# A change to a kernel

A Trainium2 kernel in raw Bass. Each change is traced through the code before it is run; then its result is given, and at the end why.

## The inputs

From the reference program:

~~~python
D_MODEL = 1024
BATCH = 1
SEQ = 512
DEPTH = 2
MIX_WIDTH = D_MODEL // 2
RET_HEADS = 4
RET_V_DIM = MIX_WIDTH // RET_HEADS
RET_QK_DIM = RET_V_DIM // 2
RET_CHUNK = 128
SC_WIDTH = MIX_WIDTH
SC_KERNEL = 3
CF_WIDTH = MIX_WIDTH
CF_KERNEL = 31
N_BRANCH = 3
D_FF = int(round(8 * D_MODEL / 3 / 256)) * 256
FFN_KERNEL = 3
ROPE_BASE = 10000.0
EPS = 1e-6
IN_SIZES = [RET_HEADS * RET_QK_DIM, RET_HEADS * RET_QK_DIM, MIX_WIDTH, MIX_WIDTH,
            SC_WIDTH, SC_WIDTH, SC_WIDTH, CF_WIDTH, CF_WIDTH, N_BRANCH * D_MODEL]
IN_WIDTH = sum(IN_SIZES)
CHUNK = 64
GM_WIDTH = 1024
GM_GROUPS = 4
GM_BLOCK = 128
MLA_HEADS = 8
MLA_NOPE = 128
MLA_ROPE = 64
MLA_VDIM = 128
MLA_QK_DIM = MLA_NOPE + MLA_ROPE
MLA_Q_RANK = 384
MLA_KV_RANK = 256
MLA_WIDTH = MLA_HEADS * MLA_VDIM
ROPE_THETA = 10000.0
Q_BLOCK = 128
LRU_WIDTH = 1280
LRU_BLOCKS = 16
LRU_BW = LRU_WIDTH // LRU_BLOCKS
LRU_C = 8.0
CONV_W = 4
N_IN = sum(IN_SIZES_2)
_drawn_inputs = setup_inputs
def setup_inputs(seed=0):
    out = dict(first_inputs(seed))
    for name, value in second_inputs(seed + 1).items():
        if name != "x":
            out[name + "_2"] = value
    return out
def setup_inputs(seed=0):
    import zlib
    import numpy as np
    out = dict(_drawn_inputs(seed))
    spreads = {}
    factors = {'cf_ln_b': 6.903,
     'pre_norm_g_2': 3.065,
     'gm_ln_g_2': 8.0,
     'gm_ln_b_2': 8.0,
     'gm_bs_2': 7.64,
     'mla_q_norm_g_2': 8.0,
     'mla_kv_norm_g_2': 8.0,
     'lru_conv_b_2': 22.772,
     'lru_b_a_2': 64.0,
     'lru_b_x_2': 64.0,
     'post_norm_g_2': 4.797}
    for name, (base, spread) in spreads.items():
        noise = np.random.default_rng([zlib.crc32(name.encode()), seed]).standard_normal(out[name].shape)
        drawn = base * np.exp(spread * noise) if base else spread * noise
        out[name] = __import__('jax').numpy.asarray(drawn.astype(out[name].dtype))
    for name, factor in factors.items():
        out[name] = (out[name] * factor).astype(out[name].dtype)
    return out
~~~

## The kernel

This version passes the check below. Parts that the changes do not touch are left out, as marked.

~~~python
from contextlib import ExitStack
import concourse.bass as bass
import numpy as np
from concourse import mybir
F32 = mybir.dt.float32
F32R = mybir.dt.float32r
ALU = mybir.AluOpType
ACT = mybir.ActivationFunctionType
AX_X = mybir.AxisListType.X
P = 128
S = 512
NT = S // P
EPS = 1e-6
MLA_SCALE = (128 + 64) ** -0.5
CH = 1024
D1 = {"q": 0, "k": 256, "v": 512, "g": 1024, "sb": 1536, "sc": 2048, "sx": 2560, "ca": 3072, "cb": 3584,
      "gate": 4096}
D2 = {"u": 0, "v": 1024, "za": 2048, "cq": 3072, "ckv": 3456, "kr": 3712, "zb": 3776, "xc": 4800, "zc": 6080,
      "gate": 7360}
NF = 22
def fm(name, arr, layer, ks, cols, row=0):
    return (name, [(arr, layer, row + k * P, P, cols) for k in ks])
def rng(a, n=P):
    return (a, a + n)
FAR = (((1, 0, 32),), ((-1, 64, 64), (1, 0, 64)), ((-1, 112, 16), (1, 0, 16)), ((-1, 64, 64), (1, 0, 64)), ((-1, 96, 32),))
def stacked(j):
    return j % 5 % 2 == 0
# ... lines 28 to 33 stand in the diff
        for c, n in WO:
            out.append((f"{L}/wo{c}{n}", [(w, l, (2 * c + i) * P, P, rng(512 * n, 512)) for i in range(2)]))
    for l in range(2):
        A = "w_in"
        def one(nm, base, j):
            out.append(fm(f"{l}/{nm}{j}", A, l, range(8), rng(base + j * P)))
# ... lines 40 to 68 left out
    for l in range(2):
        A, L = "w_in_2", l + 2
# ... lines 71 to 93 left out
        def proj(nm, w, nk, b):
            def gate(j):
                one(f"gate{nm}_", D2["gate"] + 1024 * b, j)
            def product(j):
                if nk == 8:
                    out.append(fm(f"{L}/pr{nm}_{j}", w, l, range(8), rng(j * P)))
                else:
                    out.append(fm(f"{L}/pr{nm}_{j}", w, l, range(5), rng(j * P)))
                    out.append(fm(f"{L}/pr{nm}_{j}+", w, l, range(5, 10), rng(j * P)))
# ... lines 103 to 105 left out
            for n, j in enumerate(PAIR_J[nm]):
                gate(j)
                gate(j + 1)
                product(2 * n)
                product(2 * n + 1)
            if nm == "b":
# ... lines 112 to 121 stand in the diff
            one("za", D2["za"], j)
        proj("a", "w_proj_a_2", 8, 0)
        for h in range(2):
            for j in range(5 * h, 5 * h + 5):
                one("xc", D2["xc"], j)
            one("zc", D2["zc"], 5 * h)
            for j in range(5 * h, 5 * h + 5):
                out.append((f"{L}/lru{j}", [(w, l, kind, j, "lru") for w in ("lru_w_a_2", "lru_w_x_2")
                                            for kind in ("own", "far")]))
                if j % 5 < 4:
                    one("zc", D2["zc"], j + 1)
# ... lines 133 to 135 left out
def width(chunk):
    return sum(P if p[4] == "lru" else p[4][1] - p[4][0] for p in chunk[1])
def vec_map(items):
    at, out = 0, {}
# ... lines 140 to 143 left out
V1, NV1 = vec_map([("scw", 12), ("cfw", 124), ("cfb", 4),
                   ("lng", 4), ("lnb", 4), ("fcw", 132)])
V2, NV2 = vec_map([("qg", 3), ("kvg", 2), ("cw", 40), ("cb", 10), ("ba", 10), ("bx", 10),
# ... lines 147 to 165 stand in the diff
    if c not in PART:
        return (("lo", c),)
    return ("sums", CHUNKS[c][0][:-2], 3), ("lo", c + 2)
SUMS_AT = {"b": (64, 65, 66, 55), "a": (46, 47, 48, 54), "c": (31, 28, 29, 30)}
def sums_free(name, q):
    L, nm, j = int(name[0]), name[6], int(name[8])
# ... lines 172 to 174 left out
    return {"b": ("done", ("ob", L, 7)), "a": ("gated", L, "b", 7), "c": c}[nm]
SLOT, FURTHER = CH + 64, 16
# ... lines 177 to 196 left out
class Signal:
    value = {}
    def __init__(self, sem, step=1):
        self.sem, self.step, self.n = sem, step, 0
    def up(self, *events):
        self.n += self.step
        for e in events:
            Signal.value[e] = (self.sem, self.n)
        return self.sem, self.step
def at(*event):
    return Signal.value.get(event, (None, 0))
# ... lines 208 to 211 left out
    def wait_ge(self, sem, value):
        pass
# ... lines 214 to 216 left out
    def wait_ge(self, sem, value):
        assert sem is not None and value > 0, "a wait for what nothing signals"
        if self.past.get(id(sem), 0) < value:
            self.past[id(sem)] = value
            self.e.wait_ge(sem, value)
class Banks:
    def __init__(self):
        self.turn, self.held, self.tile, self.of = 0, set(), [None] * 8, {}
    def take(self, key, hold=False):
        while self.turn in self.held:
            self.turn = (self.turn + 1) % 8
        b = self.turn
        self.turn = (b + 1) % 8
        if hold:
            self.held.add(b)
        before, self.tile[b], self.of[key] = self.tile[b], key, b
        return b, before
    def let_go(self, key):
        self.held.discard(self.of[key])
    def take_from(self, key, old, hold=False):
# ... lines 237 to 239 left out
        before, self.tile[b], self.of[key] = self.tile[b], key, b
# ... lines 241 to 247 left out
        for _ in range(n):
# ... lines 249 to 267 left out
    for L in (0, 1):
# ... lines 269 to 274 left out
    for L in (2, 3):
# ... lines 276 to 289 left out
def steps(L, b, n):
    after = [f"{L}/gate{b}_{PAIR_J[b][n + 1]}*{q}" for q in range(3)] if n + 1 < len(PAIR_J[b]) else \
# ... lines 292 to 296 left out
SUM_AT = {"q": (61, 32, 35), "k": (67, 38, 40), "ln": (62, 24, 28)}
# ... lines 298 to 310 left out
def build(nc, x_in, wst, vec, cst, tab, gmb, gains_in, out):
    ctx = ExitStack()
    with ctx:
        def sb(name, shape, dt):
            return ctx.enter_context(nc.sbuf_tensor(name, shape, dt))
        def sem(name):
            return ctx.enter_context(nc.semaphore(name))
# ... lines 318 to 328 left out
        wl = sb("wl", [P, NSP * CH], F32R)
# ... lines 330 to 332 left out
        half, eps = sm[:, 144:152], sm[:, 152:153]
        views = {}
        zeros = nc.alloc_sbuf_tensor_at("zeros", [P, P], F32, offset=base + 4 * 50 * S)[:, :]
        def view(kind, dt, col, n):
            name = f"{kind}{col}_{n}"
            if name not in views:
                views[name] = nc.alloc_sbuf_tensor_at(name, [P, n], dt, offset=base + 4 * col)[:, :]
            return views[name]
        def F(i, n=1):
            return view("f", F32, i * S, n * S)
        def R(i):
            return view("h", F32R, 0, 16 * S)[:, i * S:(i + 1) * S] if i < 16 else view("r", F32R, i * S, S)
        def pair(hi, lo, n):
            return [(R(hi + k), R(lo + k)) for k in range(n)]
        def xt(t, n):
            return X[:, (2 * t + n) * S:(2 * t + n + 1) * S]
# ... lines 349 to 365 left out
        def mixed(m, lo, dt=F32R):
            name = f"mixed{m}{lo}{'f' if dt == F32 else ''}"
            if name not in views:
                col = NB * S + PLACE[m] + lo * CH
                views[name] = nc.alloc_sbuf_tensor_at(name, [P, CH], dt, offset=base + 4 * col)[:, :]
            return views[name]
        def quarter(hf, a):
            t = slice(256 * hf, 256 * hf + 256)
            return [(R(4 * a + k)[:, t], R(8 + 4 * a + k)[:, t]) for k in range(4)]
        def h_quarter(lo, hf, a):
            h = view("h", F32R, 0, 16 * S)[:, (8 * lo + 4 * a) * S:(8 * lo + 4 * a + 4) * S].bitcast(F32)
            return h.rearrange("p (k s) -> p k s", k=4)[:, :, 256 * hf:256 * hf + 256]
        def combined(m):
# ... lines 379 to 384 stand in the diff
            return [raw[:, (r + q // 2) % NRAW, (S if q else 0):(2 * S if q else S)], t] if q < 3 else [t]
        def stat(t):
# ... lines 387 to 394 left out
        def split_at(c):
            if c in KEPT:
                return tuple(view("r", F32R, i * S, CH) for i in KEPT[c])
            n = RING[c] % NSP * SLOT + (FURTHER if c in PART or CHUNKS[c][0] in IN_HALVES else 0)
            m = RING[c] % NSP * CH
            return wh[:, n:n + CH], wl[:, m:m + CH]
# ... lines 401 to 406 left out
        def vec1(L, name, n=0):
            return vt[:, L % 2, V1[name] + n:]
        def vec2(L, name, n=0):
            return vt[:, L % 2, V2[name] + n:]
        s_raw = [sem(f"s_raw{i}") for i in range(NRAW)]
        s_out = sem("s_out")
        group_done = Signal(sem("s_group_done"))
        hi_cut, lo_cut = (Signal(sem(n)) for n in ("s_hi_cut", "s_lo_cut"))
        act_tile, act_hi, act_square = (Signal(sem(n)) for n in ("s_act_tile", "s_act_hi", "s_act_square"))
        dve_tile, dve_lo, dve_tap, dve_col = (Signal(sem(n)) for n in ("s_dve_tile", "s_dve_lo", "s_dve_tap",
                                                                       "s_dve_col"))
        pool_tile, pool_sum, pool_col = (Signal(sem(n)) for n in ("s_pool_tile", "s_pool_sum", "s_pool_col"))
        signals = [group_done, hi_cut, lo_cut, act_tile, act_hi, act_square, dve_tile, dve_lo, dve_tap,
                   dve_col, pool_tile, pool_sum, pool_col]
# ... lines 421 to 426 stand in the diff
            if name not in loads:
                loads[name] = sem(f"s_{name}")
            Signal.value[("landed", name)] = (loads[name], 16)
            return loads[name], 16
        def lru_tmp(j):
            return F(52 + j % 2), F(66 + j % 3), F(54 + j % 2), F(64 + j % 2)
        banks = Banks()
        def bank(key):
            return ps[:, banks.of[key], :]
        def tensor(e, w):
            def take(key, hold=False):
                b, before = banks.take(key, hold)
                if before is not None:
                    w.wait_ge(*at("free", before))
                return ps[:, b, :]
            def take_from(key, old, hold=False):
                b, before = banks.take_from(key, old, hold)
                w.wait_ge(*at("free", before))
# ... lines 445 to 447 left out
            def three(o, ah, al, bh, bl, start, stop):
                mm(o, ah, bh, start, False)
                mm(o, ah, bl, False, False)
                return mm(o, al, bh, False, stop)
            def weights(name):
                c = NAME[name]
                w.wait_ge(*at("hi", c))
                w.wait_ge(*at("lo", c))
                return split_at(c)
# ... lines 457 to 466 left out
            def slot(name):
                for step in BESIDE.get(NAME[name], ()):
                    small_step(*step)
# ... lines 470 to 526 left out
            def rows_by(B, t, n, ks, xs, h, l, cols, last_k, closes=None):
                ts = slice(t * P, (t + 1) * P)
# ... lines 529 to 531 left out
                ends = (("done", ("y", B, t, n)),) if ks[-1] == last_k else ()
# ... lines 533 to 549 left out
            def boundary(B, xs):
                def rows(ts):
# ... lines 552 to 582 left out
            def after(B, order):
# ... lines 584 to 589 left out
            def gate_proj(L, b, g, p, ys, ready):
# ... lines 591 to 594 left out
                for j in range(8):
# ... lines 596 to 606 left out
                    closes = (("closed", NAME[name]),) if j % 2 else ()
                    last.then_inc(*group_done.up(("done", key), *closes))
# ... lines 609 to 616 left out
            def two_tiles(L, name, between):
                c = NAME[f"{name}*0"]
                first, second, third = (take((name, i)) for i in "abc")
                product(first, name, 0, 0, quarter(0, 0), True).then_inc(*group_done.up(("done", (name, "p1"))))
                for m in "1643":
                    w.wait_ge(*at("mixed_lo", L, m))
                product(second, name, 0, 1, combined("1"), True).then_inc(*group_done.up(("done", (name, "n5")), ("closed", c)))
                product(third, name, 1, 0, quarter(0, 1), True, True).then_inc(*group_done.up(("done", (name, "p2"))))
                w.wait_ge(*at("copied", name, "p1"))
                product(first, name, 1, 1, combined("6")).then_inc(*group_done.up(("done", (name, "u2")), ("closed", c + 1)))
                w.wait_ge(*at("copied", name, "n5"))
                product(second, name, 2, 0, combined("4"), False, True).then_inc(*group_done.up(("done", (name, "p3"))))
                between(0)
                w.wait_ge(*at("copied", name, "u2"))
                product(first, name, 2, 1, combined("3")).then_inc(*group_done.up(("done", (name, "u3")), ("closed", c + 2)))
                between(1)
                w.wait_ge(*at("copied", name, "u3"))
# ... lines 634 to 639 stand in the diff
                    key, n = ("pr", L, b, j), 8 if len(ys) == 8 else 5
                    for k0 in range(ks[0] - ks[0] % n, ks[-1] + 1, n):
                        name = f"{L}/pr{b}_{j}" + ("+" if k0 else "")
                        h, l = weights(name)
                        o = take(key) if ks[0] == 0 and k0 == 0 else bank(key)
# ... lines 645 to 649 left out
                        ends = (("done", key),) if part[-1] == len(ys) - 1 else ()
                        ends += (("closed", NAME[name]),) if part[-1] == k0 + n - 1 else ()
                        if ends:
                            last.then_inc(*group_done.up(*ends))
                whole = range(len(ys))
                cut = len(ys) // 2
# ... lines 656 to 661 stand in the diff
                for n, j in enumerate(PAIR_J[b]):
                    two_tiles(L, f"{L}/gate{b}_{j}", lambda i: some(2 * n + (i > 1), (whole[:cut], whole[cut:], whole)[i]))
                if b == "b":
# ... lines 665 to 667 left out
            def mixer1(L):
# ... lines 669 to 676 left out
                for c in range(4):
                    slot(f"{L}/v{c}")
                    h, l = weights(f"{L}/v{c}")
                    for t in range(NT):
                        ts = slice(t * P, (t + 1) * P)
# ... lines 682 to 685 left out
                        if c == 3:
                            closes = (("closed", NAME[f"{L}/v3"]),) if t == NT - 1 else ()
                            last.then_inc(*group_done.up(("done", ("v", L, t)), *closes))
                        elif t == NT - 1:
                            last.then_inc(*group_done.up(("closed", NAME[f"{L}/v{c}"])))
# ... lines 691 to 729 left out
            def mixer2(L):
# ... lines 731 to 736 left out
                for p in range(2):
                    slot(f"{L}/qr{p}")
                    h, l = weights(f"{L}/qr{p}")
                    for j in range(2):
# ... lines 741 to 744 left out
                        closes = (("closed", NAME[f"{L}/qr{p}"]),) if j else ()
                        last.then_inc(*group_done.up(("done", ("qr", L, 2 * p + j)), *closes))
                for n in range(2):
                    h, l = weights(f"{L}/vb{n}")
                    for t in range(NT):
                        o = take(("vb", L, n, t))
                        ts = slice(t * P, (t + 1) * P)
# ... lines 752 to 755 left out
                        closes = (("closed", NAME[f"{L}/vb{n}"]),) if t == NT - 1 else ()
# ... lines 757 to 782 left out
                def turn(h):
                    for a, ms in enumerate(((0,), (1,), (2, 3))):
# ... lines 785 to 791 left out
                        last.then_inc(*group_done.up(("done", ("pt", L, h, a))))
                def values(h):
                    o = take(("ob", L, h))
                    for a in range(3):
                        w.wait_ge(*at("turned", L, h, a))
                    for t in range(NT):
                        w.wait_ge(*at("vb", L, h // 4, t))
                        last = mm(o[:, t * P:S], F(47 + 4 * (h // 4) + t)[:, (h % 4) * P:(h % 4 + 1) * P],
                                  prob(h % 2)[:, TRI[t]:TRI[t] + S - t * P], t == 0, t == NT - 1)
                    last.then_inc(*group_done.up(("done", ("ob", L, h))))
                def last_gate(some):
# ... lines 803 to 807 left out
                    if some[-1] == 7:
                        last.then_inc(*group_done.up(("done", name), ("closed", NAME[name])))
                heads(0)
                scores(0)
                for h in range(8):
# ... lines 813 to 816 left out
                    if h:
                        values(h - 1)
                    turn(h)
                    if h < 7:
                        scores(h + 1)
# ... lines 822 to 843 stand in the diff
                for j in range(8):
                    if j < 7:
                        for nm in ("u", "za"):
                            tile(f"{L}/{nm}{j + 1}", xs)
                    for m in (j, j + 1) if j % 2 == 0 else ():
                        o = take(("mix", L, m))
                        w.wait_ge(*at("masked", L))
                        for b in range(NT):
# ... lines 852 to 854 left out
                        last.then_inc(*group_done.up(("done", ("mix", L, m))))
                gate_proj2(L, "a", pair(16, 24, 8), ("a_lo", L))
                for hf in range(2):
# ... lines 858 to 860 left out
                    for j in range(5 * hf, 5 * hf + 5):
# ... lines 862 to 864 left out
                        for c, key in ((0, "ra"), (2 * P, "ri")):
# ... lines 866 to 873 left out
                            closes = (("closed", NAME[f"{L}/lru{j}"]),) if key == "ri" else ()
                            last.then_inc(*group_done.up(("done", (key, L, j)), *closes))
# ... lines 876 to 888 left out
            after(0, ("e0", "e1", "t2", "e2", "t3", "e3"))
# ... lines 890 to 894 left out
        def scalar(e, w):
            cut_at = [0]
            def cut(upto):
# ... lines 898 to 905 stand in the diff
                    elif RING[c] >= NSP:
                        w.wait_ge(*at("closed", RING_AT[RING[c] - NSP]))
                    h, _ = split_at(c)
                    if c not in PART:
                        e.copy(h[:, 0:WIDTH[c]], sources(c)[0]).then_inc(*hi_cut.up(("hi", c)))
                        continue
                    for i, f in enumerate(sources(c)):
                        if i or PART[c] == 3:
                            w.wait_ge(*at("sums", CHUNKS[c][0][:-2], PART[c]))
                        e.copy(h[:, i * S:(i + 1) * S], f).then_inc(*hi_cut.up(("hi", c, i)))
            def slot(name):
                cut(NAME[name] + LA)
                for step in BESIDE.get(NAME[name], ()):
                    small_step(*step)
            def small_step(what, L=None, i=None, j=None):
                if what == "tap" and i == 30:
                    w.wait_ge(*at("glu", L, j))
                    w.wait_ge(*at("landed", f"vec{L}"))
                    e.activation(F(20 + j), F(16 + j), ACT.Identity, bias=vec1(L, "cfb", j)[:, 0:1],
                                 scale=vec1(L, "cfw", 31 * j + 30)[:, 0:1]).then_inc(*act_tile.up(("tap", L, 30, j)))
                elif what == "ret_norm":
                    rs = small(2 + i % 2)
                    w.wait_ge(*at("r_shift", L, i))
                    for n in range(NT):
                        ts = slice(n * P, (n + 1) * P)
                        e.activation(F(40 + i)[:, ts], bank(("o", L, i))[:, ts], ACT.Identity, bias=rs[:, 4 + n:5 + n],
                                     scale=rs[:, n:n + 1]).then_inc(*act_tile.up(("r_norm", L, i, n), ("free", ("o", L, i))))
# ... lines 933 to 941 left out
                elif what in ("ln_split", "ln_split2"):
                    second = what[8:]
                    acc, hi, _ = SUM_AT["ln"]
# ... lines 945 to 951 left out
                elif what == "n_split":
                    acc, hi, _ = SUM_AT[i]
# ... lines 954 to 962 left out
                elif what == "n_squares":
                    tiles, acc, tmp, D = ((47, 48, 49), 61, (62, 63), 384) if i == "q" else ((50, 51), 67, (68,), 256)
# ... lines 965 to 1000 left out
            def copied(key, dst, event, *more):
                w.wait_ge(*at("done", key))
                for x in more:
                    w.wait_ge(*x)
                e.copy(dst, bank(key)).then_inc(*act_tile.up(event, ("free", key)))
# ... lines 1006 to 1052 left out
            def gate_sigmoid(L, b, j):
                key = f"{L}/gate{b}_{j}"
                w.wait_ge(*at("done", key))
                w.wait_ge(*at(*gate_free(L, b, j)))
                e.activation(gate_at(L, b, j), bank(key), ACT.Sigmoid).then_inc(
                    *act_tile.up(("gate", L, b, j), ("free", key)))
# ... lines 1059 to 1073 left out
                e.copy(dst, bank((name, i))[:, halves(0)]).then_inc(*act_tile.up(("copied", name, what)))
# ... lines 1075 to 1214 left out
            def mixer2(L):
# ... lines 1216 to 1293 left out
                def turn(h):
                    for a, c in ((1, 384), (2, 384)):
                        key = ("pt", L, h, a)
                        w.wait_ge(*at("done", key))
                        if h > 1:
                            w.wait_ge(*at("done", ("ob", L, h - 2)))
                        e.copy(prob(h % 2)[:, TRI[a]:TRI[a] + c], bank(key)[:, 0:c]).then_inc(
                            *act_tile.up(("turned", L, h, a), ("free", key)))
                heads(0)
                scores(0)
                for h in range(8):
# ... lines 1305 to 1310 left out
                    turn(h)
                    if h < 7:
                        scores(h + 1)
# ... lines 1314 to 1327 stand in the diff
                for j in range(8):
                    if j < 7:
                        for nm in ("u", "za"):
# ... lines 1331 to 1336 left out
                    e.activation(q2, bank(key), ACT.Sigmoid).then_inc(*act_tile.up(("za_gate", L, j)))
# ... lines 1338 to 1342 left out
                for hf in range(2):
                    for t in range(5):
# ... lines 1345 to 1352 left out
                        e.activation(F(16 + t), bank(key), ACT.Identity, bias=vec2(L, "cb", j)[:, 0:1],
                                     scale=vec2(L, "cw", 4 * j + 3)[:, 0:1]).then_inc(*act_tile.up(("xc_tap", L, j, 0)))
# ... lines 1355 to 1429 left out
        def vector(e, w):
# ... lines 1431 to 1449 left out
                        e.tensor_copy(l[0:64, :, 1, :], h[0:64, :, 1, :]).then_inc(*lo_cut.up(("lo", c)))
# ... lines 1451 to 1453 left out
            def slot(name):
                cut(NAME[name] + LA)
                for step in BESIDE.get(NAME[name], ()):
                    small_step(*step)
# ... lines 1458 to 1463 left out
            def small_step(what, L=None, i=None, j=None):
# ... lines 1465 to 1499 left out
                elif what in ("ln_split", "ln_split2"):
                    second = what[8:]
                    acc, hi, lo = SUM_AT["ln"]
                    lo_part(F(acc), R(hi), R(lo), at("ln_hi" + second, L), ("ln_lo" + second, L))
                elif what == "n_split":
                    acc, hi, lo = SUM_AT[i]
# ... lines 1506 to 1657 left out
            def gated(L, b, j):
# ... lines 1659 to 1663 left out
                events = (("gated", L, b, j), ("sum", L, b, j)) if begins else (("prod", L, b, j),)
                e.tensor_tensor(F(M + j) if begins else q, q, bank(key), ALU.mult).then_inc(
                    *dve_tile.up(("free", key), *events))
# ... lines 1667 to 1831 left out
            def mixer2(L):
# ... lines 1833 to 1836 left out
                def after():
# ... lines 1838 to 1937 left out
                def turn(h):
                    key = ("pt", L, h, 0)
                    w.wait_ge(*at("done", key))
                    if h > 1:
                        w.wait_ge(*at("done", ("ob", L, h - 2)))
                    e.tensor_copy(prob(h % 2)[:, TRI[0]:TRI[0] + S], bank(key)).then_inc(
                        *dve_tile.up(("turned", L, h, 0), ("free", key)))
                def values(h):
                    key, z = ("ob", L, h), F(ZB_AT[h])
                    w.wait_ge(*at("done", key))
                    w.wait_ge(*at("z_silu", L, h))
                    e.scalar_tensor_tensor(out=z, in0=z, scalar=0.5, in1=bank(key), op0=ALU.mult, op1=ALU.mult).then_inc(
                        *dve_tile.up(("b_out", L, h), ("free", key)))
# ... lines 1951 to 1954 left out
                for h in range(8):
# ... lines 1956 to 1959 left out
                    if h:
                        values(h - 1)
                    turn(h)
# ... lines 1963 to 1968 left out
                values(7)
                b_lo(7)
# ... lines 1971 to 1979 stand in the diff
                for j in range(8):
                    if j < 7:
# ... lines 1982 to 1984 left out
                    bs = F(45)[:, g * P:(g + 1) * P].unsqueeze(1).to_broadcast([P, NT, P])
                    w.wait_ge(*at("done", key))
                    w.wait_ge(*at("landed", f"ws{L - 2}1"))
                    if j > 2:
                        w.wait_ge(*at("a_hi", L, j - 3))
                    e.tensor_tensor(q[:, :].rearrange("p (b i) -> p b i", b=NT),
                                    bank(key)[:, :].rearrange("p (b i) -> p b i", b=NT), bs, ALU.add).then_inc(
                        *dve_tile.up(("mixed", L, j), ("free", key)))
# ... lines 1993 to 2090 left out
        def gpsimd(e, w):
# ... lines 2092 to 2095 left out
            def small_step(what, L=None, i=None, j=None):
# ... lines 2097 to 2105 left out
                elif what == "ln_sum":
                    acc = F(62)
# ... lines 2108 to 2121 left out
                elif what == "n_squares":
                    acc, tmp = (61, (62, 63)) if i == "q" else (67, (68,))
# ... lines 2124 to 2163 left out
            def sums(name):
                r, t = RAW_OF[NAME[f"{name}*0"]], [F(i) for i in SUMS_AT[name[6]]]
                one, two = raw[:, r % NRAW, :], raw[:, (r + 1) % NRAW, :]
                w.wait_ge(s_raw[r % NRAW], 16 * (r // NRAW + 1))
                w.wait_ge(s_raw[(r + 1) % NRAW], 16 * ((r + 1) // NRAW + 1))
                for q, (a, b) in enumerate(((one[:, 0:S], two[:, 0:S]), (t[0], two[:, S:2 * S]), (two[:, 0:S], two[:, S:2 * S]),
                                            (t[1], one[:, S:2 * S]))):
                    w.wait_ge(*at(*sums_free(name, q)))
                    if q in (1, 3):
                        w.wait_ge(*at("sums", name, q // 2))
                    e.tensor_tensor(t[q], a, b, ALU.add).then_inc(*pool_tile.up(("sums", name, q)))
# ... lines 2175 to 2180 left out
            def mix(L, B):
                A, N = mixed("3", 0, F32), mixed("3", 1, F32)
# ... lines 2183 to 2206 left out
            def add_gated(L, b, js=range(8)):
                M = 48 if L < 2 else 56
                before = {1: 0, 2: 1, "a": "b", "c": "a"}[b]
                for j in js:
                    w.wait_ge(*at("prod", L, b, j))
                    w.wait_ge(*at("sum", L, before, j))
                    events = (("gated", L, b, j), ("sum", L, b, j)) + ((("merged", L, j),) if b in (2, "c") else ())
                    e.tensor_tensor(F(M + j), F(M + j), gate_at(L, b, j), ALU.add).then_inc(*pool_sum.up(*events))
            def mixer1(L):
                if L:
                    w.wait_ge(*at("done", ("y", 2, 3, 1)))
                for i in range(2):
                    e.dma_start(F(52 + i), tab[:, i * S:(i + 1) * S]).then_inc(*landed(f"{('cos', 'sin')[i]}{L}"))
                for h in range(4):
                    e.dma_start(F(54 + h), tab[:, (2 + h) * S:(3 + h) * S]).then_inc(*landed(f"dec{L}{h}"))
                n = NV2 if L else NV
                e.dma_start(vt[:, 1 - L, 0:n], vec[L + 1][:, 0:n]).then_inc(*landed(f"vec{L + 1}"))
# ... lines 2224 to 2239 left out
            def mixer2(L):
                w.wait_ge(*at("done", ("y", L + 2, 3, 1)))
                w.wait_ge(*at("done", ("tr", L + 2, 3, 1)))
                for i in range(2):
                    e.dma_start(F(59 + i), tab[:, i * S:(i + 1) * S]).then_inc(*landed(f"{('cos', 'sin')[i]}{L}"))
                if L == 2:
                    e.dma_start(vt[:, 1, 0:NV2], vec[3][:, 0:NV2]).then_inc(*landed("vec3"))
                save_rows(L + 2)
                small_step("n_squares", L, "q")
                small_step("n_squares", L, "k")
# ... lines 2250 to 2262 stand in the diff
                for j in range(8):
                    q, q2 = F(49 + j % 3), F(52 + j % 2)
                    w.wait_ge(*at("u_mix", L, j))
                    w.wait_ge(*at("za_silu", L, j))
                    e.tensor_tensor(q, q, q2, ALU.mult).then_inc(*pool_tile.up(("a_prod", L, j)))
                for b in "ac":
                    for j in PAIR_J[b]:
                        sums(f"{L}/gate{b}_{j}")
# ... lines 2271 to 2280 left out
        def sync(e, w):
            def rows_in(i):
                e.dma_start(X[:, 2 * i * S:(2 * i + 2) * S], x_in[:, 2 * i * S:(2 * i + 2) * S]).then_inc(*landed(f"x{i}"))
            rows_in(0)
            rows_in(1)
            e.dma_start(ct[:, :], cst).then_inc(*landed("cst"))
# ... lines 2287 to 2300 left out
            def far(L, j):
# ... lines 2302 to 2305 left out
                for g in range(times):
                    dst, row = R(37 + t + (0 if stacked(j) else 10 * g)), tall * g
                    for d, r, n in FAR[t]:
                        last = (g, d) == (times - 1, FAR[t][-1][0])
                        e.dma_start(dst[row:row + n, :].bitcast(F32), R((21, 26)[g % 2] + t + d)[r:r + n, :].bitcast(F32)).then_inc(
                            *far_done[t].up(*((("far", L, j),) if last else ())))
                        row += n
            for c in range(len(RAWS)):
                if c >= NRAW:
                    for event in released(c - NRAW):
                        w.wait_ge(*at(*event))
# ... lines 2317 to 2322 left out
                e.dma_start(raw[:, c % NRAW, 0:width(RAWS[c])], wst[c, :, 0:width(RAWS[c])]).then_inc(s_raw[c % NRAW], 16)
# ... lines 2324 to 2326 left out
                if c == NRAW - 1:
                    e.dma_start(vt[:, 0, :], vec[0]).then_inc(*landed("vec0"))
            for t in range(NT):
# ... lines 2330 to 2332 left out
            w.wait_ge(s_out, 32 * NT)
        programs = ((tensor, nc.tensor), (scalar, nc.scalar), (vector, nc.vector), (gpsimd, nc.gpsimd), (sync, nc.sync))
        for program, _ in programs:
            program(Dry(), DryWaits())
        for s in signals:
            s.n = 0
        banks.__init__()
# ... lines 2340 to 2346 stand in the diff
        d = np.zeros((2, 1280, 1280), np.float32)
        for b in range(16):
            d[:, 80 * b:80 * b + 80, 80 * b:80 * b + 80] = a[w][:, b]
        dense[w] = d
    for n, (_, pieces) in enumerate(chunks):
        c = 0
        for p in pieces:
            if p[4] == "lru":
                w, l, kind, j, _ = p
                of = dense[w][l][:, j * P:(j + 1) * P]
                rows = [of[j * P:(j + 1) * P]]
                if kind == "far":
                    rows = [of[(j + d) * P + r:(j + d) * P + r + m] for d, r, m in FAR[j % 5]] * (4 if stacked(j) else 1)
# ... lines 2360 to 2392 left out
def pack_gains(a):
    out = np.zeros((7, P, 4 * S), np.float32)
    after = [None] + [a[n][l] for l in range(2) for n in ("norm_mix_post", "norm_ffn_post")] + list(a["post_norm_g_2"])
    before = [a[n][l] for l in range(2) for n in ("norm_mix_pre", "norm_ffn_pre")] + list(a["pre_norm_g_2"]) + [None]
# ... lines 2397 to 2411 left out
    return np.eye(P, dtype=np.float32), t.reshape(P, 6 * S)
# ... lines 2413 to 2433 left out
~~~

## The check

Each version is built for the chip and then run in the instruction-level simulator with its race detector on. The run must end, and the outputs must be finite and agree with the reference within bounds. A version can fail by a data race, a semaphore race, a deadlock, NaN or inf, wrong values, a read of memory that it has not written, or a refusal by the build. The simulator fills memory that was never written with NaN and refuses most reads of bytes that still belong to an earlier tile.

## Change 1, to the kernel above

~~~diff
--- before.py
+++ after.py
@@ -28,6 +28,9 @@
 AHEAD = {0: 1, 1: 1, 2: 1}
 PAIR_J = {"b": (3, 5), "a": (2, 4, 6), "c": (2, 4, 6)}
 WO = [(c, n) for c in range(4) for n in range(2)]
+VA_READ = [(0, 0), (0, 1), (0, 2), (0, 3), (1, 2), (1, 3)]
+def va_rows(L, n, c):
+    return (f"{L}/va{n}_{c}", [("w_in_2", L - 2, (2 * c + i) * P, P, rng(D2["v"] + 512 * n, 512)) for i in range(2)])
 def plan():
     out = []
     def output(L, w, l):
@@ -112,10 +115,8 @@
                 gate(7)
             for j in range(2 * len(PAIR_J[nm]), 8):
                 product(j)
-        for n in range(2):
-            for c in range(4):
-                out.append((f"{L}/va{n}_{c}", [(A, l, (2 * c + i) * P, P, rng(D2["v"] + 512 * n, 512))
-                                               for i in range(2)]))
+        for n, c in VA_READ:
+            out.append(va_rows(L, n, c))
         proj("b", "w_proj_b_2", 8, 1)
         for j in range(8):
             one("u", D2["u"], j)
@@ -147,19 +148,26 @@
                    ("lam", 10)])
 NV = max(NV1, NV2)
 RAWS = plan()
+STORED = RAWS + [va_rows(L, 1, c) for L in (2, 3) for c in range(2)]
+ROW_OF = {name: r for r, (name, _) in enumerate(STORED)}
+VA_SUMS = {"va0_3": (1, 2), "va1_3": (3, 4)}
+VA_SUM_AT = {1: (36, 38), 2: (40, 42), 3: (56, 58), 4: (40, 42)}
 PAIRS = [f"{L}/gate{nm}_{j}" for L in (2, 3) for nm in "bac" for j in PAIR_J[nm]]
 def places():
     out, r = [], 0
     while r < len(RAWS):
         name = RAWS[r][0]
         out += [(f"{name}*{q}", r, q) for q in range(4)] if name in PAIRS else [(name, r, None)]
+        for m in VA_SUMS.get(name[2:], ()):
+            out += [(f"{name[0]}/vs{m}_{c}", None, m) for c in range(2)]
         r += 2 if name in PAIRS else 1
     return out
 CHUNKS = places()
 NAME = {name: c for c, (name, _, _) in enumerate(CHUNKS)}
 RAW_OF = [r for _, r, _ in CHUNKS]
-PART = {c: q for c, (_, _, q) in enumerate(CHUNKS) if q is not None}
-WIDTH = [width(RAWS[r]) if q is None else CH // 2 if q == 3 else CH for _, r, q in CHUNKS]
+PART = {c: q for c, (_, r, q) in enumerate(CHUNKS) if r is not None and q is not None}
+VA_SUM = {c: VA_SUM_AT[m][int(name[-1])] for c, (name, r, m) in enumerate(CHUNKS) if r is None}
+WIDTH = [CH if r is None else width(RAWS[r]) if q is None else CH // 2 if q == 3 else CH for _, r, q in CHUNKS]
 NRAW, NSP, LA = 4, 4, 2
 def released(r):
     c = RAW_OF.index(r) if r in RAW_OF else RAW_OF.index(r - 1)
@@ -379,6 +387,8 @@
             return [tuple(mixed(m, lo)[:, 256 * k:256 * k + 256] for lo in range(2)) for k in range(4)]
         def sources(c):
             r, q = RAW_OF[c], PART.get(c)
+            if c in VA_SUM:
+                return [F(VA_SUM[c], 2)]
             if q is None:
                 return [raw[:, r % NRAW, 0:WIDTH[c]]]
             t = F(SUMS_AT[CHUNKS[c][0][6]][q])
@@ -421,6 +431,8 @@
         swap_done = [Signal(sem(f"s_swap{r}"), 16) for r in range(5)]
         spread_done = {r: Signal(sem(f"s_spread{r}"), 16) for r in (0, 2)}
         far_done = [Signal(sem(f"s_far{t}"), 16) for t in range(5)]
+        va_sum = {(m, c): Signal(sem(f"s_va_sum{m}_{c}"), 16) for m in (1, 2, 3) for c in range(2)}
+        signals += list(va_sum.values())
         signals += swap_done + list(spread_done.values()) + far_done
         loads = {}
         def landed(name):
@@ -634,6 +646,35 @@
                 product(first, name, 3, 0, quarter(1, 1), False, True).then_inc(
                     *group_done.up(("done", (name, "c21")), ("closed", c + 3)))
                 between(2)
+            def va_product(L, acc, rows, chunks, what, xs, start=False, stop=False, after=None):
+                names = [f"{L}/{rows}{c}" for c in chunks]
+                keys = [("va", L, acc, t) for t in range(2)]
+                if start:
+                    for key in keys:
+                        take(key)
+                def half(n, t):
+                    h, l = split_at(NAME[names[n]])
+                    if after and n == 0:
+                        w.wait_ge(*at("copied", "va", L, after, t))
+                    for i in range(2):
+                        k, ts = 2 * n + i, slice(t * P, (t + 1) * P)
+                        last = three(bank(keys[t]), xs[k][0][:, ts], xs[k][1][:, ts], h[:, i * S:(i + 1) * S],
+                                     l[:, i * S:(i + 1) * S], start and k == 0, stop and k == 3)
+                    ends = (("done", ("va", L, what, t)),) if n else ()
+                    ends += (("closed", NAME[names[n]]),) if t else ()
+                    if ends:
+                        last.then_inc(*group_done.up(*ends))
+                if what == "u3":
+                    for name in names:
+                        weights(name)
+                    for t in range(2):
+                        for n in range(2):
+                            half(n, t)
+                    return
+                for n in range(2):
+                    weights(names[n])
+                    for t in range(2):
+                        half(n, t)
             def gate_proj2(L, b, ys, ready):
                 xs = pair(0, 8, 8)
                 def some(j, ks, halved=False):
@@ -656,6 +697,7 @@
                 if b == "b":
                     banks.let_go(f"{L}/gateb_1")
                     banks.let_go(f"{L}/gateb_2")
+                    banks.turn = banks.of["va", L, "c", 0]
                 else:
                     for j in range(2):
                         tile(f"{L}/gate{b}_{j}", xs)
@@ -822,22 +864,14 @@
                     else:
                         last_gate(range(6, 8))
                 values(7)
-                for n in range(2):
-                    o = [take(("va", L, n, t)) for t in range(NT)]
-                    for c in range(4):
-                        name = f"{L}/va{n}_{c}"
-                        h, l = weights(name)
-                        for t in range(NT):
-                            ts = slice(t * P, (t + 1) * P)
-                            for i in range(2):
-                                k = 2 * c + i
-                                last = three(o[t], R(k)[:, ts], R(8 + k)[:, ts], h[:, i * S:(i + 1) * S],
-                                             l[:, i * S:(i + 1) * S], k == 0, k == 7)
-                            closes = (("closed", NAME[name]),) if t == NT - 1 else ()
-                            if c == 3:
-                                last.then_inc(*group_done.up(("done", ("va", L, n, t)), *closes))
-                            elif closes:
-                                last.then_inc(*group_done.up(*closes))
+                va_product(L, "a", "va0_", (0, 1), "p1", quarter(0, 0), True)
+                va_product(L, "c", "va0_", (2, 3), "p2", quarter(0, 1), True, True)
+                w.wait_ge(*at("mixed_lo", L, "3"))
+                va_product(L, "b", "vs1_", (0, 1), "n5", combined("1"), True)
+                va_product(L, "a", "vs2_", (0, 1), "u2", combined("6"), after="p1")
+                va_product(L, "b", "va1_", (2, 3), "p3", combined("4"), False, True, after="n5")
+                va_product(L, "a", "vs3_", (0, 1), "u3", combined("3"), after="u2")
+                va_product(L, "a", "vs4_", (0, 1), "c21", quarter(1, 1), False, True, after="u3")
                 gate_proj2(L, "b", pair(16, 24, 8), ("b_lo", L))
                 for nm in ("u", "za"):
                     tile(f"{L}/{nm}0", xs)
@@ -898,8 +932,10 @@
                 while cut_at[0] <= min(upto, len(CHUNKS) - 1):
                     c = cut_at[0]
                     cut_at[0] += 1
-                    r = RAW_OF[c] + PART.get(c, 0) // 2
-                    if PART.get(c) != 3:
+                    if c in VA_SUM:
+                        w.wait_ge(*at("va_summed", CHUNKS[c][0]))
+                    elif PART.get(c) != 3:
+                        r = RAW_OF[c] + PART.get(c, 0) // 2
                         w.wait_ge(s_raw[r % NRAW], 16 * (r // NRAW + 1))
                     if c in KEPT:
                         w.wait_ge(*at(*KEPT_FROM[c]))
@@ -1314,14 +1350,36 @@
                     else:
                         gate_head(7)
                 b_hi(7)
-                for n in range(2):
-                    for c in range(4):
-                        slot(f"{L}/va{n}_{c}")
-                    for t in range(NT):
-                        copied(("va", L, n, t), F(32 + 2 * t, 2)[:, n * S:(n + 1) * S], ("va", L, n, t))
-                    if n == 0:
-                        gate_sigmoid(L, "b", 1)
-                        gate_sigmoid(L, "b", 2)
+                def va_kept(acc, what, t, dst, *events):
+                    w.wait_ge(*at("done", ("va", L, what, t)))
+                    e.copy(F(dst), bank(("va", L, acc, t))).then_inc(*act_tile.up(("copied", "va", L, what, t), *events))
+                slot(f"{L}/va0_0")
+                slot(f"{L}/va0_1")
+                gate_sigmoid(L, "b", 1)
+                gate_sigmoid(L, "b", 2)
+                slot(f"{L}/va0_2")
+                for t in range(2):
+                    va_kept("a", "p1", t, 32 + 2 * t)
+                slot(f"{L}/va0_3")
+                slot(f"{L}/vs1_0")
+                slot(f"{L}/vs1_1")
+                for t in range(2):
+                    va_kept("b", "n5", t, 37 + 2 * t)
+                slot(f"{L}/vs2_0")
+                slot(f"{L}/vs2_1")
+                for t in range(2):
+                    va_kept("a", "u2", t, 33 + 2 * t)
+                slot(f"{L}/va1_2")
+                slot(f"{L}/va1_3")
+                slot(f"{L}/vs3_0")
+                slot(f"{L}/vs3_1")
+                for t in range(2):
+                    va_kept("a", "u3", t, 36 + 2 * t)
+                slot(f"{L}/vs4_0")
+                slot(f"{L}/vs4_1")
+                for t in range(2):
+                    w.wait_ge(*at("va", L, 1, 2 + t))
+                    va_kept("a", "c21", t, 36 + 2 * t, ("va", L, 0, 2 + t), ("free", ("va", L, "a", t)))
                 gate_proj2(L, "b")
                 for nm in ("u", "za"):
                     slot(f"{L}/{nm}0")
@@ -1971,9 +2029,27 @@
                 w.wait_ge(*at("landed", f"ws{L - 2}0"))
                 e.memset(F(44)[64:128, :].rearrange("p (g i) -> p g i", g=4)[:, :, 0:64], 0.0).then_inc(
                     *dve_tile.up(("masked", L)))
-                for n_ in range(2):
-                    for c in range(4):
-                        slot(f"{L}/va{n_}_{c}")
+                for name in ("va0_0", "va0_1", "va0_2", "va0_3", "vs1_0"):
+                    slot(f"{L}/{name}")
+                for t in range(2):
+                    w.wait_ge(*at("copied", "va", L, "p1", t))
+                    w.wait_ge(*at("done", ("va", L, "p2", t)))
+                    e.tensor_tensor(F(32 + 2 * t), F(32 + 2 * t), bank(("va", L, "c", t)), ALU.add).then_inc(
+                        *dve_tile.up(("va", L, 0, t), ("free", ("va", L, "c", t))))
+                for name in ("vs1_1", "vs2_0", "vs2_1", "va1_2", "va1_3"):
+                    slot(f"{L}/{name}")
+                for t in range(2):
+                    w.wait_ge(*at("copied", "va", L, "u2", t))
+                    w.wait_ge(*at("done", ("va", L, "p3", t)))
+                    e.tensor_tensor(F(33 + 2 * t), bank(("va", L, "b", t)), F(33 + 2 * t), ALU.subtract).then_inc(
+                        *dve_tile.up(("va", L, 1, t), ("free", ("va", L, "b", t))))
+                slot(f"{L}/vs3_0")
+                slot(f"{L}/vs3_1")
+                for t in range(2):
+                    w.wait_ge(*at("copied", "va", L, "u3", t))
+                    e.tensor_tensor(F(37 + 2 * t), F(37 + 2 * t), F(36 + 2 * t), ALU.subtract).then_inc(
+                        *dve_tile.up(("va", L, 1, 2 + t)))
+                    slot(f"{L}/vs4_{t}")
                 gate_proj2(L, "b")
                 for nm in ("u", "za"):
                     slot(f"{L}/{nm}0")
@@ -2250,13 +2326,39 @@
                 for r in (4, 0, 1, 2, 3):
                     roped(L, r, 59)
                 mix(L, L + 2)
+                def va_load(m, c, row):
+                    e.dma_start(F(VA_SUM_AT[m][c], 2), wst[ROW_OF[f"{L}/{row}"], :, :]).then_inc(
+                        *va_sum[m, c].up(("va_begun", L, m, c)))
+                def va_add(m, c, row, after, event):
+                    w.wait_ge(*at(*after))
+                    e.dma_start(F(VA_SUM_AT[m][c], 2), wst[ROW_OF[f"{L}/{row}"], :, :], accum_op=ALU.add).then_inc(
+                        *va_sum[m, c].up(event))
+                w.wait_ge(*at("done", ("kn", L, 7)))
+                va_load(1, 0, "va0_0")
+                va_load(1, 1, "va0_1")
+                va_load(2, 0, "va0_0")
                 w.wait_ge(*at("done", ("s", L, 7, 3)))
+                va_load(2, 1, "va0_1")
+                for c in range(2):
+                    va_add(1, c, f"va1_{c}", ("va_begun", L, 1, c), ("va_summed", f"{L}/vs1_{c}"))
                 for i in range(2):
+                    e.dma_start(F(44 + i), gmb[L - 2, :, (4 + i) * S:(5 + i) * S]).then_inc(*landed(f"ws{L - 2}{i}"))
+                for c in range(2):
+                    va_add(2, c, f"va1_{c}", ("va_begun", L, 2, c), ("va_two", L, c))
+                w.wait_ge(*at("done", ("ob", L, 6)))
+                va_load(3, 0, "va1_0")
+                va_load(3, 1, "va1_1")
+                for c in range(2):
+                    va_add(2, c, f"va1_{c + 2}", ("va_two", L, c), ("va_summed", f"{L}/vs2_{c}"))
+                for c in range(2):
+                    va_add(3, c, f"va1_{c + 2}", ("va_begun", L, 3, c), ("va_summed", f"{L}/vs3_{c}"))
+                for c in range(2):
+                    va_add(2, c, f"va0_{c + 2}", ("lo", NAME[f"{L}/vs2_{c}"]), ("va_summed", f"{L}/vs4_{c}"))
+                sums(f"{L}/gateb_3")
+                for i in range(2):
+                    w.wait_ge(*at("lo", NAME[f"{L}/vs4_{i}"]))
                     e.dma_start(F(40 + 2 * i, 2), gmb[L - 2, :, 2 * i * S:(2 * i + 2) * S]).then_inc(
                         *landed(f"ln{L - 2}{i}"))
-                for i in range(2):
-                    e.dma_start(F(44 + i), gmb[L - 2, :, (4 + i) * S:(5 + i) * S]).then_inc(*landed(f"ws{L - 2}{i}"))
-                sums(f"{L}/gateb_3")
                 sums(f"{L}/gateb_5")
                 for i in range(4):
                     small_step("layer_norm", L, i)
@@ -2340,7 +2442,7 @@
         for program, engine in programs:
             program(engine, Waits(engine))
 def pack_weights(a):
-    chunks = plan()
+    chunks = STORED
     out = np.zeros((len(chunks), P, CH), np.float32)
     dense = {}
     for w in ("lru_w_a_2", "lru_w_x_2"):
~~~

### Trace

**Step 1, the diff in order.**
- Hunk 1 adds `VA_READ` and `va_rows`, which builds one packed row.
- Hunk 2 makes the plan stream six va rows (va0_0..3, va1_2, va1_3) instead of eight.
- Hunk 3 adds `STORED`, `ROW_OF`, `VA_SUMS` and `VA_SUM_AT`. Chunks vs1..vs4 get raw index `None`, and `PART` and `WIDTH` are adapted.
- Hunk 4 has `sources` return F(36..43) or F(56..59).
- Hunk 5 adds six semaphores `va_sum[m, c]`.
- Hunks 6 and 8 replace 8 chunks by 4 time tiles with seven block products in banks a, b, c (two each).
- Hunk 7 sets `banks.turn`.
- Hunk 9 makes scalar's `cut` wait `va_summed`.
- Hunks 10 and 11 evacuate and combine on scalar and vector into F(32..39).
- Hunk 12 has gpsimd build sums by accumulating DMA, and moves the ws and ln loads.
- Hunk 13 packs `STORED`.

**Step 2, the algebra.** Let A11, A12, A22 be `quarter(0,0)`, `quarter(0,1)`, `quarter(1,1)`. Let B11 = va0_{0,1}, B21 = va0_{2,3}, B12 = va1_{0,1}, B22 = va1_{2,3}. The DMAs give vs1 = B11+B12, vs2 = B11+B12+B22, vs3 = B12+B22, vs4 = vs2+B21. `sums` builds the gate pair's four sums identically: one0+two0, then +two1, two0+two1, then +one1. `two_tiles` pairs them with "1", "6", "3" and `quarter(1,1)`, exactly as here.

Winograd's form with B12, B21, A12 and A22 negated gives C11 = p1+p2, C12 = (n5+p3)-u2, C22 = n5-u3 and C21 = u3+A22·vs4. The code has `F(32+2t)` plus bank c, bank b minus `F(33+2t)`, `F(37+2t)` minus `F(36+2t)`, and c21 accumulated in bank a. The signs agree, provided the left-out `mix` gives the same operands that the gates already use.

**Step 3, result places.** Tile t, half n belongs at F(32+2t+n). p1 goes to 32, 34 and becomes C11. u2 goes to 33, 35 and becomes C12. n5 goes to 37, 39 and becomes C22 of tiles 2 and 3. u3 goes to 36, 38, and c21 replaces it there. The c21 copy waits `("va", L, 1, 2 + t)`, signalled by the subtraction that reads u3. All eight places are correct.

**Step 4, do n5 copies overwrite vs1 too early?** vs1_0 lies in F36–37 and vs1_1 in F38–39. `done n5` is attached at n=1, after `weights` waited hi and lo of both chunks. Hi and lo cuts are therefore over when scalar writes 37; u3 into 36 comes later still.

**Step 5, sum buffers and semaphores.** `va_sum[2,0]` rises 16 (load), 32 (B12), 48 (B22), 64 (B21). The waits before the adds are `va_begun` = 16, `va_two` = 32, then `("lo", vs2_0)`. The last follows scalar's wait for 48, so the last add cannot overtake the vs2 reads. `va_sum[1]` and `va_sum[3]` rise 16, 32, each add waiting the load. The Trainium skill's page on DMA says two accumulating accesses to the same bytes need the earlier one's full completion; each has it. Accumulation is on the gpsimd queue, the only one that page allows. A place is [128, 1024], and a stored row is P by CH.

The ln load into F(40+2i) waits `lo` of vs4_i, so it cannot overwrite vs4. ws0 and ws1 still follow `done s 7 3`. `signals` gains the new semaphores, so the dry pass resets them.

**Step 6, are F36–43 and F56–59 free at the first load?** q's split lies at 32–37 and k's at 38–41. Loading 36–41 after `("done", ("kn", L, 7))` is sound for k. For 36–37 it needs q's last product to be issued no later than kn 7; those lines of `heads` are left out. F42–43 keep the old wait on `s 7 3`. F56–59 wait for `done ob 6`; rope tables at 59 are used on gpsimd before `mix`, but `ZB_AT`, `prob` and the softmax rows are not printed. No printed line contradicts these waits.

**Step 7, PSUM.** Two gate banks are held, so the takes a0, a1, c0, c1, b0, b1 fill the other six. Bank a: `start` at k=0 of p1, then u2 waits `copied p1`, u3 waits `copied u2`, c21 waits `copied u3`, each per t before n=0. Bank b: p3 waits `copied n5`. Bank c is read after `done p2`. No engine reads a bank that TensorE is writing. Each bank has one start and one accumulation group, so no other group's bits are cleared. Free events exist for a (scalar), b and c (vector), which `gate_proj2` needs after turning to c0. The held gate banks get `free` from the moved sigmoids.

**Step 8, does the chunk ring deadlock?** Order: va0_0..3 (0–3), vs1 (4,5), vs2 (6,7), va1_2,3 (8,9), vs3 (10,11), vs4 (12,13), gate b (14..). With LA = 2 and NSP = 4:
- Scalar's slot va0_2 cuts 4, waiting `va_summed vs1_0` and closed 0. gpsimd needs only `s 7 3`, already issued by TensorE.
- Slot vs1_0 cuts 6, needing closed 2 (p2's first chunk), whose hi and lo were cut earlier.
- Slot va1_3 cuts 11, needing closed 7 (u2), which needs p1's copies and vs2's cuts.
- Slot vs3_0 cuts 12, needing closed 8 (p3, after `copied n5`) and the B21 add after lo 6. Vector cut 6 at vs1_0.
- Slot vs4_0 cuts 14, needing closed 10 (u3) and gate sums; gpsimd reaches `sums` of gateb_3 before it waits for lo of vs4.

Vector reaches vs4_0 through vs3_0, before `copied u3`. Its slot vs4_0 needs hi 14, which scalar cuts after both u3 copies and before waiting `("va", L, 1, 2)`. No cycle appears.

**Step 9, `mixed_lo`.** Only "3" is waited, where the gates wait all of "1643". "3" supplies `mix`'s scratch A and N, which suggests it is completed last, and one lo semaphore would cover the rest. Where vector issues these cuts is left out; nothing printed places them after va.

**Step 10, consumers of va.** Old copies signalled n=0 before n=1 on one engine. Now `("va", L, 1, 2)` on vector precedes `("va", L, 0, 2)` on scalar. A consumer waiting only for n=1 would race on F36 and F38. The layer-norm waits are left out, so this remains a possibility, weakened by separate events being kept for both halves.

**Step 11, packing and shapes.** `STORED` begins with `RAWS`, so sync's `wst[c]` indices are unchanged; the four extra rows are at the end. `released` finds only integer rows. Operands are 128-column stationary and 512-column moving F32R slices, as before, one bank each.

**Step 12, weighing.** No printed line gives a fault. The riskiest access is the B21 accumulation into F40–43, closed by the wait on `("lo", vs2_c)`. Remaining risk is a data race from unseen tenants of F36–37 and F56–59, or from the layer-norm waits. The forecast is a pass.

Verdict before the run: it passes the check (chance of passing: 72 in 100).

### Result

The version read memory that it had not written, or went out of bounds.

~~~text
RuntimeError: Attempt to read data for sbuf tensor f16384_1024_143 (id: 109) accessed memory that's potentially conflicting with
  - f16384_512_179 (line 347, 
~~~

## Trying a fix

The message names a read of `f16384_1024_143`. By `view`, column 16384 is 32 * 512 and width 1024, so this is `F(32, 2)`. The bytes conflict with `f16384_512_179`, which is `F(32)`; line 347 belongs to that tensor and is the allocation in `view`. Before the change, `copied` wrote both halves through `F(32 + 2 * t, 2)`. Now `va_kept` writes p1 through `F(32)`, and vector adds bank c through `F(32)`, so the bytes belong to the narrow tensor when a left-out reader, likely the layer norm, opens the wide one. All eight places have the same slip, 33 to 39 included. The repair must write and read each half as a slice of the wide view. The reader is not printed and the wide view also held the sums at 36 to 39, so the writers in scalar and vector are the place to mend.

~~~diff
--- before.py
+++ after.py
@@ -1353,5 +1353,6 @@
                 def va_kept(acc, what, t, dst, *events):
                     w.wait_ge(*at("done", ("va", L, what, t)))
-                    e.copy(F(dst), bank(("va", L, acc, t))).then_inc(*act_tile.up(("copied", "va", L, what, t), *events))
+                    half = F(dst - dst % 2, 2)[:, dst % 2 * S:(dst % 2 + 1) * S]
+                    e.copy(half, bank(("va", L, acc, t))).then_inc(*act_tile.up(("copied", "va", L, what, t), *events))
                 slot(f"{L}/va0_0")
                 slot(f"{L}/va0_1")
@@ -2035,5 +2036,6 @@
                     w.wait_ge(*at("copied", "va", L, "p1", t))
                     w.wait_ge(*at("done", ("va", L, "p2", t)))
-                    e.tensor_tensor(F(32 + 2 * t), F(32 + 2 * t), bank(("va", L, "c", t)), ALU.add).then_inc(
+                    o = F(32 + 2 * t, 2)[:, 0:S]
+                    e.tensor_tensor(o, o, bank(("va", L, "c", t)), ALU.add).then_inc(
                         *dve_tile.up(("va", L, 0, t), ("free", ("va", L, "c", t))))
                 for name in ("vs1_1", "vs2_0", "vs2_1", "va1_2", "va1_3"):
@@ -2042,5 +2044,6 @@
                     w.wait_ge(*at("copied", "va", L, "u2", t))
                     w.wait_ge(*at("done", ("va", L, "p3", t)))
-                    e.tensor_tensor(F(33 + 2 * t), bank(("va", L, "b", t)), F(33 + 2 * t), ALU.subtract).then_inc(
+                    o = F(32 + 2 * t, 2)[:, S:2 * S]
+                    e.tensor_tensor(o, bank(("va", L, "b", t)), o, ALU.subtract).then_inc(
                         *dve_tile.up(("va", L, 1, t), ("free", ("va", L, "b", t))))
                 slot(f"{L}/vs3_0")
@@ -2048,5 +2051,6 @@
                 for t in range(2):
                     w.wait_ge(*at("copied", "va", L, "u3", t))
-                    e.tensor_tensor(F(37 + 2 * t), F(37 + 2 * t), F(36 + 2 * t), ALU.subtract).then_inc(
+                    o = F(36 + 2 * t, 2)
+                    e.tensor_tensor(o[:, S:2 * S], o[:, S:2 * S], o[:, 0:S], ALU.subtract).then_inc(
                         *dve_tile.up(("va", L, 1, 2 + t)))
                     slot(f"{L}/vs4_{t}")
~~~

Every write and read of the eight result places now goes through the four wide views that the version before the change used, so no narrow tensor owns their bytes. Addresses, order and semaphore counts stay the same, and no space is added. The remaining risk is what the refusal hid: a layer-norm wait that covers only one half's event, or an unseen tenant of 36 to 43 or 56 to 59. Neither has a printed sign, so a pass is likely. Chance of passing: 84 in 100.

The patched version passed the check.

The pass confirms that the refusal came from the view width at the result places. It does not tell which left-out line reads the pair; the try calls the layer norm only likely. The four edits were not run singly, and the patched version was not run on a chip. Instructions, addresses, waits and order are those of the failing version, so the patch only quiets the check. It gives up neither overlap nor any part of the change.

## Why change 1 failed

The deciding rule is the check's: most reads of bytes that still belong to an earlier tile are refused, this one among them. Ownership goes by tensor, and `view` makes a separate tensor for each width at one offset. Before the change, the removed evacuation wrote each half as a slice `[:, n * S:(n + 1) * S]` of the wide view, which kept the pair in one tensor. By the offset arithmetic in `view`, a chip would read the same, fully written bytes, so only the checker objects.

The trace in hindsight. Step 3 went wrong in what it tested. It judged places by address alone ("Tile t, half n belongs at F(32+2t+n)") and closed with "All eight places are correct", as if two names for the same bytes were interchangeable. The removed line `copied(("va", L, n, t), F(32 + 2 * t, 2)[:, n * S:(n + 1) * S], ("va", L, n, t))` showed the width in use, against the added `e.copy(F(dst), ...)`. The writers' view had changed, while no hunk changed a later reader of the finished pair.

Step 12's "No printed line gives a fault" falls with it. The race feared in step 10 is not borne out: the patched version keeps the same events and waits and passed. The semaphore counts in step 5 recount correctly.

To carry over. When a change replaces the writes to a buffer reached through aliasing views, compare the width and name of the view written with the view later read, not only the byte addresses, since this simulator tracks ownership per tensor.
